# A change to a kernel

A Trainium2 kernel in Tile. Each change is traced through the code before it is run; then its result is given, and at the end why.

## The inputs

From the reference program:

~~~python
D_MODEL = 2048
BATCH = 1
SEQ = 512
DEPTH = 2
MIX_WIDTH = D_MODEL
EPS = 1e-6
BLOCK = 128
NEG = -1e30
SWA_WIDTH = MIX_WIDTH // 2
SWA_HEAD_DIM = 64
SWA_Q_HEADS = SWA_WIDTH // SWA_HEAD_DIM
SWA_KV_HEADS = 2
SWA_GROUP = SWA_Q_HEADS // SWA_KV_HEADS
WINDOW = 128
MLA_WIDTH = MIX_WIDTH - SWA_WIDTH
MLA_V_DIM = 128
MLA_HEADS = MLA_WIDTH // MLA_V_DIM
MLA_NOPE_DIM = 128
MLA_ROPE_DIM = 64
MLA_QK_DIM = MLA_NOPE_DIM + MLA_ROPE_DIM
Q_LORA_RANK = 384
KV_LORA_RANK = 256
ROPE_THETA = 10000.0
A_Q = SWA_Q_HEADS * SWA_HEAD_DIM
A_KV = SWA_KV_HEADS * SWA_HEAD_DIM
A_GATE = SWA_WIDTH
B_GATE = MLA_WIDTH
IN_WIDTH = A_Q + 2 * A_KV + A_GATE + Q_LORA_RANK + KV_LORA_RANK + MLA_ROPE_DIM + B_GATE
kernel_name = "hybrid_swa_sink_alibi_mla_gated_trunk"
_drawn_inputs = setup_inputs
def setup_inputs(seed: int = 0) -> dict:
    key = jax.random.key(seed)
    ks = jax.random.split(key, 11)
    f32 = jnp.float32
    x = jax.random.normal(ks[0], (BATCH, SEQ, D_MODEL), f32)
    attn_norm_g = 1.0 + 0.02 * jax.random.normal(ks[1], (DEPTH, D_MODEL), f32)
    w_in = jax.random.normal(ks[2], (DEPTH, D_MODEL, IN_WIDTH), f32) * D_MODEL ** -0.5
    swa_sinks = 0.5 * jax.random.normal(ks[3], (DEPTH, SWA_Q_HEADS), f32)
    q_a_norm_g = 1.0 + 0.02 * jax.random.normal(ks[4], (DEPTH, Q_LORA_RANK), f32)
    kv_a_norm_g = 1.0 + 0.02 * jax.random.normal(ks[5], (DEPTH, KV_LORA_RANK), f32)
    w_q_b = jax.random.normal(ks[6], (DEPTH, Q_LORA_RANK, MLA_HEADS * MLA_QK_DIM), f32) * Q_LORA_RANK ** -0.5
    w_kv_b = jax.random.normal(ks[7], (DEPTH, KV_LORA_RANK, MLA_HEADS * (MLA_NOPE_DIM + MLA_V_DIM)), f32) * KV_LORA_RANK ** -0.5
    w_out = jax.random.normal(ks[8], (DEPTH, MIX_WIDTH, D_MODEL), f32) * MIX_WIDTH ** -0.5
    final_norm_g = 1.0 + 0.02 * jax.random.normal(ks[9], (D_MODEL,), f32)
    return {"x": x, "attn_norm_g": attn_norm_g, "w_in": w_in, "swa_sinks": swa_sinks,
            "q_a_norm_g": q_a_norm_g, "kv_a_norm_g": kv_a_norm_g, "w_q_b": w_q_b,
            "w_kv_b": w_kv_b, "w_out": w_out, "final_norm_g": final_norm_g}
def setup_inputs(seed=0):
    import zlib
    import numpy as np
    out = dict(_drawn_inputs(seed))
    spreads = {}
    factors = {'attn_norm_g': 7.417,
     'swa_sinks': 11.348,
     'q_a_norm_g': 8.0,
     'kv_a_norm_g': 8.0,
     'final_norm_g': 7.753}
    for name, (base, spread) in spreads.items():
        noise = np.random.default_rng([zlib.crc32(name.encode()), seed]).standard_normal(out[name].shape)
        drawn = base * np.exp(spread * noise) if base else spread * noise
        out[name] = __import__('jax').numpy.asarray(drawn.astype(out[name].dtype))
    for name, factor in factors.items():
        out[name] = (out[name] * factor).astype(out[name].dtype)
    return out
~~~

## The kernel

This version passes the check below. Parts that the changes do not touch are left out, as marked.

~~~python
from contextlib import ExitStack
import numpy as np
import concourse.bass as bass
import concourse.tile as tile
from concourse import mybir
from concourse.masks import make_identity
from concourse._compat import with_exitstack
F32 = mybir.dt.float32
F32R = mybir.dt.float32r
I32 = mybir.dt.int32
AF = mybir.ActivationFunctionType
ALU = mybir.AluOpType
P = 128
D = 2048
S = 512
L = 2
NB = S // P
KT = D // P
EPS = 1e-6
NEG = -1e30
SWA_H = 16
SWA_D = 64
MLA_H = 8
QLR = 384
KVLR = 256
ROPE = 64
MLA_SCALE = 192 ** -0.5
SLOPES = [2.0 ** (-8.0 * (h + 1) / SWA_H) for h in range(SWA_H)]
NBLK = 83
WBUF = 4
RBUF = 3
AHEAD = 3
SAHEAD = 6
LAG = 14
TDMA = 3
NWARM = 3
RLEAD = 9
RSTEPS = (8, 3)
BLOCKS = {1: (0, 0), 2: (1, 0), 3: (1, 1)}
SUMS = {5: 0, 6: 1, 7: 2, 4: 3}
STAGE = {1: "A", 7: "A", 5: "B", 6: "B", 2: "D", 4: "D", 3: "C"}
FILLS = ([3, 6, 8, 8, 8, 8, 2, 2, 1, 4], [2, 4, 6, 9, 8, 7, 1, 4, 1, 4])
@with_exitstack
def trunk_kernel(ctx: ExitStack, tc, xT, x, g_in, w_lr, w_in, sinks, g_q, g_kv, w_qn, w_qr, w_kv, w_out, g_fin,
                 cos, sin, dist, tri, cmask, qscale, islope, out):
    nc = tc.nc
    const = ctx.enter_context(tc.tile_pool(name="const", bufs=1))
    blkp = ctx.enter_context(tc.tile_pool(name="blkp", bufs=NBLK))
    wp = ctx.enter_context(tc.tile_pool(name="wp", bufs=WBUF))
    small = ctx.enter_context(tc.tile_pool(name="small", bufs=6))
    rp = ctx.enter_context(tc.tile_pool(name="rp", bufs=1))
    dram = ctx.enter_context(tc.tile_pool(name="dram", bufs=1, space=bass.MemoryType.DRAM))
    psum = ctx.enter_context(tc.tile_pool(name="psum", bufs=8, space=bass.MemoryType.PSUM))
    def blk(dt=F32):
        return blkp.tile([P, S], dt, tag="blk", name="blk")
    def bank():
        return psum.tile([P, S], F32, tag="ps", name="ps")
    def sm4(n=NB):
        return small.tile([P, 8], F32, tag="sm", name="sm", bufs=32)[:, :n]
    def load_const(src, shape, name, eng=None):
        t = const.tile(shape, F32, name=name)
        (eng or nc.gpsimd).dma_start(t, src)
        return t
    g_in_sb = load_const(g_in, [P, L, KT], "g_in_sb", nc.sync)
    ident = const.tile([P, P], F32, name="ident")
    make_identity(nc, ident)
    ones = const.tile([P, P], F32, name="ones")
    nc.vector.memset(ones, 1.0)
    ones_r = const.tile([P, P], F32R, name="ones_r")
    nc.vector.tensor_copy(ones_r, ones)
    warm = const.tile([P, 1], F32, name="warm")
    nc.scalar.activation(warm, ones[:, 0:1], AF.Tanh)
    wsrc = blk()
    nc.vector.memset(wsrc, 0.0)
    wps = bank()
    for _ in range(NWARM):
        nc.tensor.matmul(wps, lhsT=ones, rhs=wsrc, start=True, stop=True)
    g_q_sb = load_const(g_q, [P, L, 3], "g_q_sb")
    g_kv_sb = load_const(g_kv, [P, L, 2], "g_kv_sb")
# ... lines 80 to 87 left out
    sdiv_sb = const.tile([P, L, SWA_H], F32, name="sdiv_sb")
    nc.vector.tensor_tensor(out=sdiv_sb, in0=sink_sb.rearrange("p (l h) -> p l h", l=L),
                            in1=isl_sb[:, None, :].broadcast_to([P, L, SWA_H]), op=ALU.mult)
    x_scr = dram.tile([S, D], F32, name="x_scr")
    t_scr = [dram.tile([4, 2, 4, P, 1024], F32, name=f"t_scr{l}") for l in range(L)]
    def split(src, hi, lo):
        nc.scalar.copy(hi, src)
        nc.vector.tensor_tensor(out=lo, in0=src, in1=hi.bitcast(F32), op=ALU.subtract)
    def split_scaled(src, g, hi, lo):
        nc.scalar.activation(hi, src, AF.Copy, scale=g)
        nc.vector.scalar_tensor_tensor(out=lo, in0=src, scalar=g, in1=hi.bitcast(F32), op0=ALU.mult, op1=ALU.subtract)
    def mm3(ps, lh, ll, rh, rl, first, last):
        nc.tensor.matmul(ps, lhsT=lh, rhs=rh, start=first, stop=False)
        nc.tensor.matmul(ps, lhsT=lh, rhs=rl, start=False, stop=False)
        nc.tensor.matmul(ps, lhsT=ll, rhs=rh, start=False, stop=last)
    def load_weight(src, n):
        raw = blk()
        nc.sync.dma_start(raw[:, :n], src)
        return raw, n
    def split_weight(rn):
        raw, n = rn
        hi, lo = blk(F32R), blk(F32R)
        split(raw[:, :n], hi[:, :n], lo[:, :n])
        return hi, lo
    def rsqrt(v, n):
        hx = sm4(n)
        nc.vector.tensor_scalar(out=hx, in0=v, scalar1=-0.5, scalar2=None, op0=ALU.mult)
        sh = small.tile([P, 8], I32, tag="shi", name="shi", bufs=2)[:, :n]
# ... lines 116 to 126 left out
    def token_sums(ps, col, accs, t0=0, n=NB):
        for tb in range(n):
            for i, a in enumerate(accs):
                nc.tensor.matmul(ps[:, col + tb:col + tb + 1], lhsT=a[:, (t0 + tb) * P:(t0 + tb + 1) * P], rhs=ones[:, 0:1],
                                 start=i == 0, stop=i == len(accs) - 1)
    def spread(r, n=NB):
        rh = small.tile([P, NB], F32R, tag="rh", name="rh", bufs=2)[:, :n]
# ... lines 134 to 144 left out
    def square_into(acc, src, first):
        if first:
            nc.scalar.activation(acc, src, AF.Square)
        else:
            sq = blk()[:, :src.shape[1]]
            nc.scalar.activation(sq, src, AF.Square)
            nc.gpsimd.tensor_tensor(out=acc, in0=acc, in1=sq, op=ALU.add)
    def mean_rsqrt(accs, t0=0, n=NB):
        ps = bank()
        token_sums(ps, 0, accs, t0, n)
        v = sm4(n)
        nc.vector.tensor_scalar(out=v, in0=ps[:, :n], scalar1=1.0 / D, scalar2=EPS, op0=ALU.mult, op1=ALU.add)
        return rsqrt(v, n)
    def root_rsqrt(v, n):
        t, y, a, b, y2, hx = (sm4(n) for _ in range(6))
        nc.scalar.activation(t, v, AF.Sqrt)
        nc.vector.tensor_scalar(out=hx, in0=v, scalar1=-0.5, scalar2=None, op0=ALU.mult)
        nc.vector.reciprocal(y, t)
        nc.vector.tensor_tensor(out=a, in0=y, in1=y, op=ALU.mult)
        nc.vector.tensor_tensor(out=b, in0=a, in1=hx, op=ALU.mult)
        nc.vector.scalar_tensor_tensor(out=y2, in0=b, scalar=1.5, in1=y, op0=ALU.add, op1=ALU.mult)
        return y2
    class Piece:
        def __init__(self, src, c, tile_):
            self.src, self.c, self.t = src, c, tile_
            self.hl = None
        def load(self):
            o = (self.c % 2) * 512
            if o == 0:
                raw = wp.tile([P, 1024], F32, tag="wraw", name="wraw", bufs=RBUF)
                nc.sync.dma_start(raw, self.src[self.c // 2])
                self.t.raw = raw
            else:
                raw = self.t.raw
            hi = wp.tile([P, 512], F32R, tag="whi", name="whi")
            lo = wp.tile([P, 512], F32R, tag="wlo", name="wlo")
            split(raw[:, o:o + 512], hi, lo)
            self.hl = (hi, lo)
        def ready(self):
            return all(self.t.acts[self.c * 4 + j] is not None for j in range(4))
        def step(self, j):
            kt = self.c * 4 + j
            hi, lo = self.hl
            s = slice(j * P, (j + 1) * P)
            a = self.t.acts[kt]
            if kt == 0:
                self.t.ps = bank()
            mm3(self.t.ps, hi[:, s], lo[:, s], a[0], a[1], kt == 0, kt == KT - 1)
            if kt == KT - 1:
                self.t.fin(self.t.ps)
        n = 4
        ahead = AHEAD
    class Dense:
        def __init__(self, acts, fin):
            self.acts, self.fin = acts, fin
        def pieces(self, src):
            return [Piece(src, c, self) for c in range(4)]
    class Low:
        n = 1
        ahead = AHEAD
        def __init__(self, l, kt, st, first, last):
            self.l, self.kt, self.st, self.first, self.last = l, kt, st, first, last
        def load(self):
            raw = wp.tile([P, 1024], F32, tag="wraw", name="wraw", bufs=RBUF)
            nc.sync.dma_start(raw[:, :704], w_lr[self.l, self.kt])
            hi, lo, hb, lb = (wp.tile([P, 512], F32R, tag=t, name=t) for t in ("whi", "wlo", "whi", "wlo"))
            split(raw[:, 0:512], hi, lo)
            nc.scalar.copy(hb[:, 0:192], raw[:, 512:704])
            nc.vector.tensor_tensor(out=lb[:, 0:128], in0=raw[:, 512:640], in1=hb[:, 0:128].bitcast(F32), op=ALU.subtract)
            nc.vector.tensor_tensor(out=hb[:, 192:256], in0=raw[:, 640:704], in1=hb[:, 128:192].bitcast(F32), op=ALU.subtract)
            self.hl = (hi, lo, hb, lb)
        def ready(self):
            return self.st["acts"][self.kt] is not None
        def step(self, j):
            st, kt = self.st, self.kt
            if self.first:
                st["ps"] = [bank() for _ in range(6)]
            hi, lo, hb, lb = self.hl
            ah, al = st["acts"][kt]
            ps = st["ps"]
            for i in range(4):
                s = slice(i * P, (i + 1) * P)
                mm3(ps[i], hi[:, s], lo[:, s], ah, al, self.first, self.last)
            mm3(ps[4], hb[:, :P], lb[:, :P], ah, al, self.first, self.last)
            nc.tensor.matmul(ps[5], lhsT=hb[:, P:2 * P], rhs=ah, start=self.first, stop=False)
            nc.tensor.matmul(ps[5], lhsT=hb[:, P:2 * P], rhs=al, start=False, stop=self.last)
    class Prod:
        n = 2
        ahead = SAHEAD
        def __init__(self, st, g, q, k, first, last, toks=(0, 1)):
            self.st, self.g, self.q, self.k, self.first, self.last, self.toks = st, g, q, k, first, last, toks
            self.n = len(toks)
            self.mate = None
            self.pair = False
            self.keep = False
        def src(self):
            st, g, kk = self.st, self.g, self.k // 2
            if self.q in BLOCKS:
                a, b = BLOCKS[self.q]
                return w_out[st.l, a, b, g, kk]
            return t_scr[st.l][SUMS[self.q], g, kk]
        def load(self):
            need(self.st, STAGE[self.q], self.k)
            o = (self.k % 2) * 512
            if self.mate is not None:
                raw = self.mate.raw
            else:
                raw = wp.tile([P, 1024], F32, tag="wraw", name="wraw", bufs=RBUF)
                if self.pair:
                    nc.sync.dma_start(raw, self.src())
                    self.raw = raw
                else:
                    nc.sync.dma_start(raw[:, o:o + 512], self.src()[:, o:o + 512])
            if self.keep or self.k % 2:
                hi, lo = blk(F32R), blk(F32R)
            else:
                hi = wp.tile([P, 512], F32R, tag="whi", name="whi")
                lo = wp.tile([P, 512], F32R, tag="wlo", name="wlo")
            split(raw[:, o:o + 512], hi, lo)
            self.hl = (hi, lo)
        def ready(self):
            return (self.q, self.k) in self.st.S
        def step(self, j):
            st, s = self.st, self.toks[j]
            new = self.first and self.q != 3
            if new:
                st.acc_ps[self.q, self.g, s] = bank()
            ps = st.acc_ps[5 if self.q == 3 else self.q, self.g, s]
            sh, sl = st.S[self.q, self.k]
            t = slice(s * P, (s + 1) * P)
            hi, lo = self.hl
            kw = dict(skip_group_check=True)
            nc.tensor.matmul(ps, lhsT=sh[:, t], rhs=hi, start=new, stop=False, **kw)
            nc.tensor.matmul(ps, lhsT=sh[:, t], rhs=lo, start=False, stop=False, **kw)
            nc.tensor.matmul(ps, lhsT=sl[:, t], rhs=hi, start=False, stop=self.last, **kw)
            if self.last:
                prod_fin(st, self.g, self.q, s)
    class Trans:
        n = 1
        ahead = AHEAD
        def __init__(self, st, kt):
            self.st, self.kt = st, kt
        def load(self):
            pass
        def ready(self):
            while late and not all((t, self.kt // 4) in self.st.xt for t in range(NB)):
                late.pop(0)[1]()
            return True
        def step(self, j):
            st, kt = self.st, self.kt
            c = (kt % 4) * P
            ps = bank()
            for t in range(NB):
                nc.tensor.transpose(ps[:, t * P:(t + 1) * P], st.xt[t, kt // 4][:, c:c + P], identity=ident)
            hi, lo = blk(F32R), blk(F32R)
            split_scaled(ps, g_in_sb[:, st.l, kt:kt + 1], hi, lo)
            st.acts[kt] = (hi, lo)
    stream = []
    pos = {"i": 0, "j": 0, "loaded": 0, "n": 0}
    late, tlist = [], [[] for _ in range(L)]
    def later(fn, lag=LAG):
        late.append((pos["n"] + lag, fn))
    def run_late(all_=False):
        while late and (all_ or late[0][0] <= pos["n"]):
            late.pop(0)[1]()
    def sums_after(l, t, n=TDMA):
        if tlist[l]:
            g = small.tile([P, 1], F32, tag="gate", name="gate", bufs=2)
            nc.gpsimd.tensor_tensor(out=g, in0=t[:, 0:1], in1=t[:, 0:1], op=ALU.add)
        for _ in range(min(n, len(tlist[l]))):
            tlist[l].pop(0)()
    def plan_sums(l):
        def cp(dst, src):
            tlist[l].append(lambda: nc.gpsimd.dma_start(dst, src))
        def add(dst, src):
            tlist[l].append(lambda: nc.gpsimd.dma_start(dst, src, accum_op=ALU.add, max_dma_last_dim=1024))
        t, b = t_scr[l], w_out[l]
        for g in range(2):
            for kk in range(4):
                cp(t[0, g, kk], b[0, 0, g, kk])
                cp(t[2, g, kk], b[0, 1, g, kk])
                add(t[0, g, kk], b[0, 1, g, kk])
                add(t[2, g, kk], b[1, 1, g, kk])
                cp(t[1, g, kk], t[0, g, kk])
                add(t[1, g, kk], b[1, 1, g, kk])
                cp(t[3, g, kk], t[1, g, kk])
                add(t[3, g, kk], b[1, 0, g, kk])
    def prefetch(upto):
        while pos["loaded"] < min(upto, len(stream)):
            stream[pos["loaded"]].load()
            pos["loaded"] += 1
    def fill(n):
        while n > 0 and pos["i"] < len(stream):
            it = stream[pos["i"]]
            if pos["j"] == 0:
                prefetch(pos["i"] + 1 + it.ahead)
            if not it.ready():
                return
            it.step(pos["j"])
            n -= 1
            pos["n"] += 1
            run_late()
            pos["j"] += 1
            if pos["j"] == it.n:
                pos["j"] = 0
                pos["i"] += 1
    def drain_to(index):
        while pos["i"] < index:
            before = (pos["i"], pos["j"])
            fill(1)
            assert (pos["i"], pos["j"]) != before
    class Layer:
        pass
    def new_layer(l):
        st = Layer()
        st.l = l
        st.acts = [None] * KT
        st.low = {"acts": st.acts}
        st.ys, st.s12, st.S, st.want, st.done = {}, {}, {}, [], set()
        st.acc_ps, st.a, st.u, st.v, st.xt, st.ot, st.xv = {}, {}, {}, {}, {}, {}, {}
        st.q, st.ga, st.gb, st.w = {}, {}, {}, {}
        return st
    layers = [new_layer(l) for l in range(L)]
    def kv_fin(st, which):
        def fin(ps):
            t = blk()
            nc.vector.tensor_tensor(out=t, in0=ps, in1=st.R, op=ALU.mult)
            st.kv[which] = t
            sums_after(st.l, t)
        return fin
    def q_fin(st, p):
        def fin(ps):
            qt = blk()
            nc.vector.scalar_tensor_tensor(out=qt, in0=ps, scalar=qsc_sb[:, p:p + 1], in1=st.R, op0=ALU.mult, op1=ALU.mult)
            r = []
            for e in range(2):
                t = blk(F32R)
                o, x_ = e * 64, (1 - e) * 64
                nc.scalar.copy(t[o:o + 64], qt[o:o + 64])
                nc.vector.tensor_tensor(out=t[x_:x_ + 64], in0=qt[o:o + 64], in1=t[o:o + 64].bitcast(F32), op=ALU.subtract)
                r.append(t)
            st.q[p] = r
            sums_after(st.l, qt)
        return fin
    def gate_fin(st, d, i):
        def fin(ps):
            gz = blk()
            nc.vector.scalar_tensor_tensor(out=gz, in0=ps, scalar=0.5, in1=st.R, op0=ALU.mult, op1=ALU.mult)
            gt = blk()
            nc.scalar.activation(gt, gz, AF.Tanh)
            nc.vector.scalar_tensor_tensor(out=gt, in0=gt, scalar=1.0, in1=gz, op0=ALU.add, op1=ALU.mult)
            d[i] = gt
            sums_after(st.l, gt)
        return fin
    H = 256
    def need(st, stage, k):
        if (stage, k) not in st.done and (stage, k) not in st.want:
            st.want.append((stage, k))
            build(st)
    def build(st):
        for key in list(st.want):
            stage, k = key
            y0, y1 = st.ys.get(2 * k), st.ys.get(2 * k + 1)
            if stage == "A" and y0 is not None:
                hi, lo = blk(F32R), blk(F32R)
                split(y0, hi, lo)
                st.S[1, k] = (hi[:, :H], lo[:, :H])
                st.S[7, k] = (hi[:, H:], lo[:, H:])
            elif stage == "B" and y0 is not None and y1 is not None:
                s = blk()
                nc.vector.scalar_tensor_tensor(out=s[:, H:], in0=y0[:, H:], scalar=-1.0, in1=y1[:, H:],
                                               op0=ALU.mult, op1=ALU.subtract)
                nc.vector.tensor_tensor(out=s[:, :H], in0=s[:, H:], in1=y0[:, :H], op=ALU.add)
                hi, lo = blk(F32R), blk(F32R)
                split(s, hi, lo)
                st.s12[k] = s
                st.S[5, k] = (hi[:, :H], lo[:, :H])
                st.S[6, k] = (hi[:, H:], lo[:, H:])
            elif stage == "D" and y1 is not None:
                hi, lo = blk(F32R), blk(F32R)
                split(y1, hi, lo)
                st.S[2, k] = (hi[:, :H], lo[:, :H])
                st.S[4, k] = (hi[:, H:], lo[:, H:])
            elif stage == "C" and k in st.s12:
                s = st.s12[k]
                nc.vector.tensor_tensor(out=s[:, H:], in0=s[:, H:], in1=y1[:, :H], op=ALU.add)
                hl = blk(F32R)
                split(s[:, H:], hl[:, :H], hl[:, H:])
                st.S[3, k] = (hl[:, :H], hl[:, H:])
            else:
                continue
            st.want.remove(key)
            st.done.add(key)
    def put_y(st, j, y):
        if j % 2 == 0:
            nc.vector.tensor_tensor(out=y[:, H:], in0=y[:, :H], in1=y[:, H:], op=ALU.subtract)
        st.ys[j] = y
        build(st)
    def prod_fin(st, g, q, s):
        ps = st.acc_ps[q, g, s] if q != 3 else st.acc_ps[5, g, s]
        key = g, s
        if q in (1, 7):
            t = blk()
            nc.scalar.copy(t, ps)
            (st.a if q == 1 else st.v)[key] = t
        elif q == 6:
            u, v, c = blk(), st.v[key], blk()
            nc.vector.tensor_tensor(out=u, in0=ps, in1=st.a[key], op=ALU.add)
            nc.vector.tensor_tensor(out=v, in0=u, in1=v, op=ALU.add)
            nc.vector.tensor_tensor(out=c, in0=st.acc_ps[5, g, s], in1=v, op=ALU.subtract)
            st.u[key] = u
            emit(st, 2 + s, 2 + g, c)
            if g == 1 and st.l == L - 1:
                nc.vector.tensor_tensor(out=u, in0=u, in1=st.xv.pop(s), op=ALU.subtract)
        elif q == 2:
            a = st.a.pop(key)
            nc.vector.tensor_tensor(out=a, in0=ps, in1=a, op=ALU.add)
            emit(st, s, g, a)
        elif q == 4:
            v = st.v.pop(key)
            nc.vector.tensor_tensor(out=v, in0=ps, in1=v, op=ALU.add)
            emit(st, 2 + s, g, v)
        elif q == 3:
            u = st.u.pop(key)
            nc.vector.tensor_tensor(out=u, in0=ps, in1=u, op=ALU.subtract)
            emit(st, s, 2 + g, u)
    def xsrc(st, t, f):
        return (x if st.l == 0 else x_scr)[t * P:(t + 1) * P, f * S:(f + 1) * S]
    def emit(st, t, f, c):
        l = st.l
        if not st.ot:
            st.ss = small.tile([P, 4 * NB], F32, tag="ss", name="ss", bufs=2)
        st.ot[t, f] = None
        last = l == L - 1 and f == 3 and t < 2
        if not last:
            nc.gpsimd.dma_start(c, xsrc(st, t, f), accum_op=ALU.add)
        def rest():
            sq = blk()
            nc.scalar.activation(sq, c, AF.Square, accum_out=st.ss[:, t * 4 + f:t * 4 + f + 1])
            if l < L - 1:
                nc.sync.dma_start(x_scr[t * P:(t + 1) * P, f * S:(f + 1) * S], c)
                layers[l + 1].xt[t, f] = c
                return
            if t == 1 and not last:
                nc.vector.tensor_tensor(out=c, in0=c, in1=st.gf[f], op=ALU.mult)
            st.ot[t, f] = c
            if all(st.ot.get((t, i)) is not None for i in range(4)):
                finish(st, t)
        if last:
            rest()
        else:
            later(rest)
    def finish(st, t):
# ... lines 498 to 503 left out
        for f in (3, 0, 1, 2):
            c = st.ot[t, f]
            if f == 3 or t != 1:
                nc.vector.scalar_tensor_tensor(out=c, in0=c, scalar=r, in1=st.gf[f], op0=ALU.mult, op1=ALU.mult)
            elif f > 0:
                nc.scalar.activation(c, c, AF.Copy, scale=r)
            else:
                nc.vector.tensor_scalar(out=c, in0=c, scalar1=r, scalar2=None, op0=ALU.mult)
            (nc.scalar if t == 1 and f in (1, 2) else nc.sync).dma_start(out[t * P:(t + 1) * P, f * S:(f + 1) * S], c)
    def out_items(st):
        def seq(g, q, ks, **kw):
            return [Prod(st, g, q, k, k == 0, k == 7, **kw) for k in ks]
        r = seq(0, 1, range(7)) + seq(1, 1, range(7)) + seq(0, 1, [7]) + seq(1, 1, [7])
        for q in (7, 5, 6, 2, 4):
            for g in range(2):
                r += seq(g, q, range(8))
        tail = seq(0, 3, range(8))
        if st.l < L - 1:
            tail += seq(1, 3, range(8))
            for n, kt in enumerate(range(8)):
                tail.insert(len(tail) - 8 + n, Trans(layers[st.l + 1], kt))
        else:
            h0, h1 = (seq(1, 3, range(8), toks=(s,)) for s in range(2))
            for a, b in zip(h0, h1):
                a.keep = True
                b.load = (lambda a=a, b=b: setattr(b, "hl", a.hl))
            link(h0)
            tail += h0 + h1
        r += tail
        link([a for a in r if isinstance(a, Prod) and len(a.toks) == 2])
        return r
    def link(items):
        for a, b in zip(items, items[1:]):
            if (a.g, a.q) == (b.g, b.q) and a.k % 2 == 0 and b.k == a.k + 1:
                a.pair, b.mate = True, a
    marks = {}
    for l in range(L):
        st = layers[l]
        for kt in range(KT):
            if l > 0 and kt < 8:
                stream.append(Trans(st, kt + 8))
            stream.append(Low(l, kt, st.low, kt == 0, kt == KT - 1))
        marks[l, "low"] = len(stream)
        plan_sums(l)
        st.kv = {}
        for which, t in (("k", 8), ("v", 9)):
            stream += Dense(st.acts, kv_fin(st, which)).pieces(w_in[l, t])
            marks[l, which] = len(stream)
        order = [("q", 0)]
        for i in range(8):
            if i < 7:
                order.append(("q", i + 1))
            order += [("ga", i), ("gb", i)]
        for kind, i in order:
            fin = q_fin(st, i) if kind == "q" else gate_fin(st, getattr(st, kind), i)
            t = {"q": i, "ga": 10 + i, "gb": 18 + i}[kind]
            stream += Dense(st.acts, fin).pieces(w_in[l, t])
            marks[l, kind, i] = len(stream)
        stream += out_items(st)
        marks[l, "out"] = len(stream)
    def low_rank(st):
        l = st.l
        ps = st.low["ps"]
        craw, accs = [], []
        for i in range(5):
            c = blk()
            nc.vector.tensor_copy(c, ps[i])
            craw.append(c)
            if i in (0, 3):
                a = blk()
                accs.append(a)
                nc.scalar.activation(a, ps[i], AF.Square)
            else:
                square_into(accs[-1], ps[i], False)
        krp = ps[5]
        kra, krb = blk(), blk()
# ... lines 580 to 596 left out
        for a, (idx, gs) in enumerate(((range(3), g_q_sb), (range(3, 5), g_kv_sb))):
            fp = spread(f8r[:, a * NB:(a + 1) * NB])
            for n, i in enumerate(idx):
                c = craw[i]
                nc.vector.scalar_tensor_tensor(out=c, in0=c, scalar=gs[:, l, n:n + 1], in1=fp, op0=ALU.mult, op1=ALU.mult)
                hi, lo = blk(F32R), blk(F32R)
                split(c, hi, lo)
                chat.append((hi, lo))
        st.qhat, st.kvhat = chat[:3], chat[3:]
        nc.vector.tensor_tensor(out=kra[0:64], in0=kra[0:64], in1=st.R[0:64], op=ALU.mult)
# ... lines 607 to 618 left out
        st.kr = (krh, krl, kr0)
    def swa_kv(st):
        kt_sb = st.kv["k"]
        st.KH, st.KL = [], []
        for g in range(2):
# ... lines 624 to 627 left out
            for o in (0, 64):
                nc.vector.tensor_tensor(out=kl[o:o + 64], in0=src, in1=kh[g * 64:g * 64 + 64].bitcast(F32), op=ALU.subtract)
            st.KH.append(kh)
            st.KL.append(kl)
        st.K0 = blk(F32R)
        for g in range(2):
            for i, k in enumerate((st.KH[g], st.KL[g])):
                nc.scalar.copy(st.K0[:, g * 256 + i * P:g * 256 + (i + 1) * P], k[:, :P].bitcast(F32))
    def swa_v(st):
# ... lines 637 to 640 left out
        VS = []
        for hb in range(2):
            vs = blk(F32R)
            vv = vs.rearrange("p (b c) -> p b c", c=P)
            src = vps[:, hb * 256:(hb + 1) * 256].rearrange("p (b c) -> p b c", c=64)
            split(src, vv[:, :, 0:64], vv[:, :, 64:128])
            VS.append(vv)
        st.VS = VS
    def swa_scores(st, p, e):
        l, g, h = st.l, p // 4, 2 * p + e
        q = st.q[p][e]
        mx = sm4()
        pr = [blk(), blk()]
        pv = []
        for hb in range(2):
            sp = bank()
            todo = []
            for q2 in range(2):
                qb = hb * 2 + q2
                n = 128 if qb == 0 else 256
                off = 0 if q2 == 0 else (128 if hb == 0 else 256)
                k0 = 0 if qb == 0 else (qb - 1) * P
                o = sp[:, q2 * 256:(q2 + 1) * 256]
                ql = q[:, qb * P:(qb + 1) * P]
                if qb == 0:
                    nc.tensor.matmul(o, lhsT=ql, rhs=st.K0[:, g * 256:(g + 1) * 256], start=True, stop=True)
                    todo.append((qb, n, o, pr[hb][:, off:off + n]))
                    continue
                nc.tensor.matmul(o, lhsT=ql, rhs=st.KH[g][:, k0:k0 + n], start=True, stop=False)
                nc.tensor.matmul(o, lhsT=ql, rhs=st.KL[g][:, k0:k0 + n], start=False, stop=True)
                todo.append((qb, n, o, pr[hb][:, off:off + n]))
            for qb, n, o, pt in todo:
                bias = dist_sb[:, 256 - n:]
                if qb == 0:
                    nc.vector.tensor_tensor(out=pt, in0=o[:, :P], in1=bias, op=ALU.add)
                    o, bias = o[:, P:], pt
                nc.vector.tensor_tensor_reduce(out=pt, in0=o, in1=bias, scale=1.0,
                                               scalar=sdiv_sb[:, l, h:h + 1], op0=ALU.add, op1=ALU.max,
                                               accum_out=mx[:, qb:qb + 1])
                pv.append(pt)
        return pv, mx, pr
    def swa_softmax(st, p, e, pm):
        l, h = st.l, 2 * p + e
        pv, mx, pr = pm
        nb, sm, es, rc = (sm4() for _ in range(4))
        nc.vector.tensor_scalar(out=nb, in0=mx, scalar1=-SLOPES[h], scalar2=None, op0=ALU.mult)
        for qb in range(NB):
            nc.scalar.activation(pv[qb], pv[qb], AF.Exp, bias=nb[:, qb:qb + 1], scale=SLOPES[h],
                                 accum_out=sm[:, qb:qb + 1])
        nc.scalar.activation(es, nb, AF.Exp, bias=sink_sb[:, l * SWA_H + h:l * SWA_H + h + 1])
        nc.vector.tensor_tensor(out=sm, in0=sm, in1=es, op=ALU.add)
        nc.vector.reciprocal(rc, sm)
        c = blk()
        nc.vector.tensor_tensor(out=c[:, P:2 * P], in0=pv[1][:, :P], in1=pv[1][:, P:], op=ALU.add)
        both = pr[1].rearrange("p (q h c) -> p q h c", h=2, c=P)
        nc.vector.tensor_tensor(out=c[:, 2 * P:].rearrange("p (q c) -> p q c", c=P), in0=both[:, :, 0, :],
                                in1=both[:, :, 1, :], op=ALU.add)
        nc.scalar.activation(c[:, :P], pv[0], AF.Copy, scale=rc[:, 0:1])
        c3 = c[:, P:].rearrange("p (q c) -> p q c", c=P)
        nc.vector.tensor_tensor(out=c3, in0=c3, in1=rc[:, 1:, None].broadcast_to([P, 3, P]), op=ALU.mult)
        return c
# ... lines 702 to 736 left out
    def mla_weights(st, h):
        l, hp = st.l, h // 2
        raw = {}
        if h % 2 == 0:
            raw["qr"] = load_weight(w_qr[l, hp], 384)
        raw["qn"] = load_weight(w_qn[l, h], 384)
        if h % 2 == 0:
            raw["k"] = load_weight(w_kv[l, 0, hp], 512)
            raw["v"] = load_weight(w_kv[l, 1, hp], 512)
        for n, rn in raw.items():
            yield
            st.w[n] = split_weight(rn)
# ... lines 749 to 760 left out
        st.qrs = []
# ... lines 762 to 777 left out
        hi, lo = blk(F32R), blk(F32R)
        split(ps, hi, lo)
        st.vtok.append((hi, lo))
    def mla_q(st):
        nh, nl = st.w["qn"]
        ps = bank()
        for k in range(3):
            c = slice(k * P, (k + 1) * P)
            mm3(ps, nh[:, c], nl[:, c], st.qhat[k][0], st.qhat[k][1], k == 0, k == 2)
        qh, ql = blk(F32R), blk(F32R)
        split(ps, qh, ql)
        return qh, ql
    def mla_k(st, e):
        kw = st.w["k"]
        ps = bank()
        for k in range(2):
            c = slice(k * 256 + e * P, k * 256 + (e + 1) * P)
            mm3(ps, kw[0][:, c], kw[1][:, c], st.kvhat[k][0], st.kvhat[k][1], k == 0, k == 1)
        kh, kl = blk(F32R), blk(F32R)
        split(ps, kh, kl)
        k0 = blk(F32R)
        split(ps[:, :P], k0[:, :P], k0[:, P:2 * P])
        return kh, kl, k0
# ... lines 801 to 813 left out
    def mla_scores(st, h, qk, e):
        qh, ql, kh, kl, k0 = qk
        krh, krl, kr0 = st.kr
        qr = st.qrs[e]
        mx = sm4()
        pa, pb, pc = blk(), blk(), blk()
        pv = [pa[:, :128], pb[:, :256], pa[:, 128:512], pc]
        for qb in range(NB):
            n = (qb + 1) * P
            c = slice(qb * P, (qb + 1) * P)
            if qb == 0:
                o = bank()[:, :2 * P]
                nc.tensor.matmul(o, lhsT=qh[:, c], rhs=k0[:, :2 * P], start=True, stop=False)
                nc.tensor.matmul(o, lhsT=qr[:, c], rhs=kr0[:, :2 * P], start=False, stop=False)
                nc.tensor.matmul(o[:, :P], lhsT=ql[:, c], rhs=k0[:, :P], start=False, stop=True)
                nc.vector.tensor_tensor(out=pv[0], in0=o[:, :P], in1=cmask_sb[:, S - P:], op=ALU.add)
                nc.vector.tensor_tensor_reduce(out=pv[0], in0=o[:, P:], in1=pv[0], scale=1.0, scalar=-3e38,
                                               op0=ALU.add, op1=ALU.max, accum_out=mx[:, 0:1])
                continue
            o = bank()[:, :n]
            mm3(o, qh[:, c], ql[:, c], kh[:, :n], kl[:, :n], True, False)
            nc.tensor.matmul(o, lhsT=qr[:, c], rhs=krh[:, :n], start=False, stop=False)
            nc.tensor.matmul(o, lhsT=qr[:, c], rhs=krl[:, :n], start=False, stop=True)
            nc.vector.tensor_tensor_reduce(out=pv[qb], in0=o, in1=cmask_sb[:, S - n:], scale=1.0, scalar=-3e38,
                                           op0=ALU.add, op1=ALU.max, accum_out=mx[:, qb:qb + 1])
        return pv, mx
    def mla_softmax(pm):
        pv, mx = pm
        nb, sm, rc = (sm4() for _ in range(3))
        nc.vector.tensor_scalar(out=nb, in0=mx, scalar1=-MLA_SCALE, scalar2=None, op0=ALU.mult)
        for qb in range(NB):
            nc.scalar.activation(pv[qb], pv[qb], AF.Exp, bias=nb[:, qb:qb + 1], scale=MLA_SCALE,
                                 accum_out=sm[:, qb:qb + 1])
        nc.vector.reciprocal(rc, sm)
        for qb in range(NB):
            if qb % 2:
                nc.scalar.activation(pv[qb], pv[qb], AF.Copy, scale=rc[:, qb:qb + 1])
            else:
                nc.vector.tensor_scalar(out=pv[qb], in0=pv[qb], scalar1=rc[:, qb:qb + 1], scalar2=None, op0=ALU.mult)
        return pv
    def mla_transpose(pv):
        r = {}
        for bank_ in ((0,), (1, 3), (2,)):
# ... lines 857 to 859 left out
            for kb in bank_:
                for qb in range(kb, NB):
                    nc.tensor.transpose(tp[:, off + (qb - kb) * P:off + (qb - kb + 1) * P],
                                        pv[qb][:, kb * P:(kb + 1) * P], identity=ident)
                spans.append((kb, off, (NB - kb) * P))
                off += (NB - kb) * P
            th, tl = blk(F32R), blk(F32R)
            split(tp[:, :off], th[:, :off], tl[:, :off])
            for kb, o_, w in spans:
                r[kb] = (th[:, o_:o_ + w], tl[:, o_:o_ + w])
        return r
    def mla_av(st, h, vtok, pt):
        e = h % 2
        av = bank()
        for n, kb in enumerate((0, 1, 3, 2)):
            vh_, vl_ = vtok[kb // 2]
            c = slice((kb % 2) * 256 + e * P, (kb % 2) * 256 + (e + 1) * P)
            mm3(av[:, kb * P:], vh_[:, c], vl_[:, c], pt[kb][0], pt[kb][1], n == 0, n == 3)
        return av
    def gated(av, gt):
        y = blk()
        nc.vector.tensor_tensor(out=y, in0=av, in1=gt, op=ALU.mult)
        return y
    layers[0].acc = blk()
    def load_x(kt):
        xt = blk()
        nc.sync.dma_start(xt, xT[:, kt, :])
        hi, lo = blk(F32R), blk(F32R)
        split_scaled(xt, g_in_sb[:, 0, kt:kt + 1], hi, lo)
        square_into(layers[0].acc, xt, kt == 0)
        layers[0].acts[kt] = (hi, lo)
    for kt in range(KT):
        load_x(kt)
        if kt < 2:
            prefetch(kt + 1)
        elif kt % 2:
            drain_to(kt // 2)
    for l in range(L):
        st = layers[l]
        def residual_rms():
            if l == 0:
                r = mean_rsqrt([st.acc])
            else:
                s = layers[l - 1].ss.rearrange("p (t f) -> p t f", f=4)
                s2, s1, v = sm4(8), sm4(), sm4()
# ... lines 905 to 911 left out
            st.R = rp.tile([P, S], F32, tag="R", name="R")
# ... lines 913 to 916 left out
        if l > 0:
            drain_to(marks[l, "low"] - RLEAD)
            residual_rms()
        drain_to(marks[l, "low"])
        lr = low_rank(st)
        wg = mla_weights(st, 0)
        next(lr)
        if l == 0:
            fill(4)
            residual_rms()
        drain_to(marks[l, "k"])
        swa_kv(st)
        next(wg)
        fill(4)
        next(lr)
        drain_to(marks[l, "v"])
        next(wg)
        fill(4)
# ... lines 935 to 937 left out
        next(wg)
        fill(3)
        next(wg)
        fill(3)
        next(wg, None)
        drain_to(marks[l, "q", 0])
        fill(4)
        qk = mla_proj(st, 0, 3)
        fill(2)
        for i in range(8):
            e2 = i % 2
            F = FILLS[e2]
            wg = mla_weights(st, i + 1) if i < 7 else iter(())
            next(wg, None)
            pm0 = swa_scores(st, i, 0)
            fill(F[0])
            pm1 = swa_scores(st, i, 1)
            c0 = swa_softmax(st, i, 0, pm0)
            fill(F[1])
            c1 = swa_softmax(st, i, 1, pm1)
            mpm = mla_scores(st, i, qk, e2)
            vtok = st.vtok
            fill(F[2])
            mla_softmax(mpm)
            pt = [swa_transpose((c0, c1), 0)]
            fill(F[3])
            pt.append(swa_transpose((c0, c1), 1))
            fill(F[4])
            next(wg, None)
            yt = blk()
            swa_av(st, i, 0, pt, yt)
            fill(F[5])
            next(wg, None)
            swa_av(st, i, 1, pt, yt)
            drain_to(marks[l, "ga", i])
            y = blk()
            nc.vector.tensor_tensor(out=y, in0=yt, in1=st.ga.pop(i), op=ALU.mult)
            put_y(st, 2 * i, y)
            fill(F[6])
            next(wg, None)
            mpt = mla_transpose(mpm[0])
            fill(F[7])
            next(wg, None)
# ... lines 981 to 983 left out
            av = mla_av(st, i, vtok, mpt)
            drain_to(marks[l, "gb", i])
            put_y(st, 2 * i + 1, gated(av, st.gb.pop(i)))
            st.q.pop(i)
        if l == L - 1:
            st.gf = []
            for f in range(4):
                t = blk()
                nc.sync.dma_start(t, g_fin[f * S:(f + 1) * S].rearrange("(o c) -> o c", o=1).broadcast_to([P, S]))
                st.gf.append(t)
            for s in range(2):
                t = blk()
                nc.sync.dma_start(t, xsrc(st, s, 3))
                st.xv[s] = t
        drain_to(marks[l, "out"])
        if l == L - 1:
            run_late(True)
def _constants():
    f = np.float32
# ... lines 1003 to 1023 left out
    def tiles(w):
        n = w.shape[2] // P
        return c(w.reshape(L, 2, 8, P, n, P).transpose(0, 4, 1, 3, 2, 5).reshape(L, n, 2, P, 8 * P))
# ... lines 1027 to 1047 left out
def kernel(**inputs):
    import concourse.bacc as bacc
    from concourse.bass_utils import run_bass_kernel_spmd
    arrays = _layout(**{k: np.asarray(v) for k, v in inputs.items()})
    arrays.update(_constants())
    nc = bacc.Bacc("TRN2", target_bir_lowering=False, num_devices=1)
    feed, args = {}, []
    for name, a in arrays.items():
        feed[f"in_{name}"] = a
        args.append(nc.dram_tensor(f"in_{name}", a.shape, mybir.dt.from_np(a.dtype), kind="ExternalInput").ap())
    out = nc.dram_tensor("out_x", (S, D), F32, kind="ExternalOutput").ap()
    with tile.TileContext(nc) as tc:
        trunk_kernel(tc, *args, out)
    r = run_bass_kernel_spmd(nc, [feed], core_ids=[0])
# ... lines 1062 to 1064 left out
~~~

## The check

Each version is built for the chip and then run in the instruction-level simulator with its race detector on. The run must end, and the outputs must be finite and agree with the reference within bounds. A version can fail by a data race, a semaphore race, a deadlock, NaN or inf, wrong values, a read of memory that it has not written, or a refusal by the build. The simulator fills memory that was never written with NaN and refuses most reads of bytes that still belong to an earlier tile. Tile gives a tile its slot at its first write; tiles of one tag take their slots in the order in which the code first writes them, while other ready work may be reordered; a deadlock over slots is found when the kernel is built.

## Change 1, to the kernel above

~~~diff
--- before.py
+++ after.py
@@ -32,7 +32,8 @@
 AHEAD = 3
 SAHEAD = 6
 LAG = 14
-TDMA = 3
+FETCH = 12
+TDMA = (3, 3, 4)
 NWARM = 3
 RLEAD = 9
 RSTEPS = (8, 3)
@@ -234,8 +235,6 @@
         def __init__(self, st, g, q, k, first, last, toks=(0, 1)):
             self.st, self.g, self.q, self.k, self.first, self.last, self.toks = st, g, q, k, first, last, toks
             self.n = len(toks)
-            self.mate = None
-            self.pair = False
             self.keep = False
         def src(self):
             st, g, kk = self.st, self.g, self.k // 2
@@ -243,24 +242,19 @@
                 a, b = BLOCKS[self.q]
                 return w_out[st.l, a, b, g, kk]
             return t_scr[st.l][SUMS[self.q], g, kk]
+        def fetch(self):
+            o = (self.k % 2) * 512
+            self.raw = blk()
+            nc.sync.dma_start(self.raw, self.src()[:, o:o + 512])
         def load(self):
             need(self.st, STAGE[self.q], self.k)
-            o = (self.k % 2) * 512
-            if self.mate is not None:
-                raw = self.mate.raw
-            else:
-                raw = wp.tile([P, 1024], F32, tag="wraw", name="wraw", bufs=RBUF)
-                if self.pair:
-                    nc.sync.dma_start(raw, self.src())
-                    self.raw = raw
-                else:
-                    nc.sync.dma_start(raw[:, o:o + 512], self.src()[:, o:o + 512])
+            raw = self.raw
             if self.keep or self.k % 2:
                 hi, lo = blk(F32R), blk(F32R)
             else:
                 hi = wp.tile([P, 512], F32R, tag="whi", name="whi")
                 lo = wp.tile([P, 512], F32R, tag="wlo", name="wlo")
-            split(raw[:, o:o + 512], hi, lo)
+            split(raw, hi, lo)
             self.hl = (hi, lo)
         def ready(self):
             return (self.q, self.k) in self.st.S
@@ -300,19 +294,19 @@
             split_scaled(ps, g_in_sb[:, st.l, kt:kt + 1], hi, lo)
             st.acts[kt] = (hi, lo)
     stream = []
-    pos = {"i": 0, "j": 0, "loaded": 0, "n": 0}
+    pos = {"i": 0, "j": 0, "loaded": 0, "fetched": 0, "n": 0}
     late, tlist = [], [[] for _ in range(L)]
     def later(fn, lag=LAG):
         late.append((pos["n"] + lag, fn))
     def run_late(all_=False):
         while late and (all_ or late[0][0] <= pos["n"]):
             late.pop(0)[1]()
-    def sums_after(l, t, n=TDMA):
+    def sums_after(l, t, n):
         if tlist[l]:
             g = small.tile([P, 1], F32, tag="gate", name="gate", bufs=2)
-            nc.gpsimd.tensor_tensor(out=g, in0=t[:, 0:1], in1=t[:, 0:1], op=ALU.add)
+            tc.keep_in_program_order(nc.gpsimd.tensor_tensor(out=g, in0=t[:, 0:1], in1=t[:, 0:1], op=ALU.add))
         for _ in range(min(n, len(tlist[l]))):
-            tlist[l].pop(0)()
+            tc.keep_in_program_order(tlist[l].pop(0)())
     def plan_sums(l):
         def cp(dst, src):
             tlist[l].append(lambda: nc.gpsimd.dma_start(dst, src))
@@ -320,16 +314,28 @@
             tlist[l].append(lambda: nc.gpsimd.dma_start(dst, src, accum_op=ALU.add, max_dma_last_dim=1024))
         t, b = t_scr[l], w_out[l]
         for g in range(2):
-            for kk in range(4):
-                cp(t[0, g, kk], b[0, 0, g, kk])
-                cp(t[2, g, kk], b[0, 1, g, kk])
-                add(t[0, g, kk], b[0, 1, g, kk])
-                add(t[2, g, kk], b[1, 1, g, kk])
-                cp(t[1, g, kk], t[0, g, kk])
-                add(t[1, g, kk], b[1, 1, g, kk])
-                cp(t[3, g, kk], t[1, g, kk])
-                add(t[3, g, kk], b[1, 0, g, kk])
+            for k2 in range(2):
+                two = [(g, k2 * 2 + i) for i in range(2)]
+                for c in two:
+                    cp(t[(2, *c)], b[(0, 1, *c)])
+                    cp(t[(0, *c)], b[(0, 0, *c)])
+                for c in two:
+                    add(t[(2, *c)], b[(1, 1, *c)])
+                    add(t[(0, *c)], b[(0, 1, *c)])
+                for c in two:
+                    cp(t[(1, *c)], t[(0, *c)])
+                for c in two:
+                    add(t[(1, *c)], b[(1, 1, *c)])
+                for c in two:
+                    cp(t[(3, *c)], t[(1, *c)])
+                for c in two:
+                    add(t[(3, *c)], b[(1, 0, *c)])
     def prefetch(upto):
+        while pos["fetched"] < min(upto + FETCH, len(stream)):
+            it = stream[pos["fetched"]]
+            if isinstance(it, Prod):
+                it.fetch()
+            pos["fetched"] += 1
         while pos["loaded"] < min(upto, len(stream)):
             stream[pos["loaded"]].load()
             pos["loaded"] += 1
@@ -370,7 +376,6 @@
             t = blk()
             nc.vector.tensor_tensor(out=t, in0=ps, in1=st.R, op=ALU.mult)
             st.kv[which] = t
-            sums_after(st.l, t)
         return fin
     def q_fin(st, p):
         def fin(ps):
@@ -384,7 +389,6 @@
                 nc.vector.tensor_tensor(out=t[x_:x_ + 64], in0=qt[o:o + 64], in1=t[o:o + 64].bitcast(F32), op=ALU.subtract)
                 r.append(t)
             st.q[p] = r
-            sums_after(st.l, qt)
         return fin
     def gate_fin(st, d, i):
         def fin(ps):
@@ -394,11 +398,15 @@
             nc.scalar.activation(gt, gz, AF.Tanh)
             nc.vector.scalar_tensor_tensor(out=gt, in0=gt, scalar=1.0, in1=gz, op0=ALU.add, op1=ALU.mult)
             d[i] = gt
-            sums_after(st.l, gt)
         return fin
     H = 256
     def need(st, stage, k):
         if (stage, k) not in st.done and (stage, k) not in st.want:
+            if stage in ("B", "C"):
+                for i in (k, k + 1):
+                    if i < 8 and (stage + "0", i) not in st.done and (stage + "0", i) not in st.want:
+                        st.want.append((stage + "0", i))
+                        build(st)
             st.want.append((stage, k))
             build(st)
     def build(st):
@@ -410,14 +418,15 @@
                 split(y0, hi, lo)
                 st.S[1, k] = (hi[:, :H], lo[:, :H])
                 st.S[7, k] = (hi[:, H:], lo[:, H:])
-            elif stage == "B" and y0 is not None and y1 is not None:
+            elif stage == "B0" and y0 is not None and y1 is not None:
                 s = blk()
                 nc.vector.scalar_tensor_tensor(out=s[:, H:], in0=y0[:, H:], scalar=-1.0, in1=y1[:, H:],
                                                op0=ALU.mult, op1=ALU.subtract)
                 nc.vector.tensor_tensor(out=s[:, :H], in0=s[:, H:], in1=y0[:, :H], op=ALU.add)
+                st.s12[k] = s
+            elif stage == "B" and ("B0", k) in st.done:
                 hi, lo = blk(F32R), blk(F32R)
-                split(s, hi, lo)
-                st.s12[k] = s
+                split(st.s12[k], hi, lo)
                 st.S[5, k] = (hi[:, :H], lo[:, :H])
                 st.S[6, k] = (hi[:, H:], lo[:, H:])
             elif stage == "D" and y1 is not None:
@@ -425,9 +434,11 @@
                 split(y1, hi, lo)
                 st.S[2, k] = (hi[:, :H], lo[:, :H])
                 st.S[4, k] = (hi[:, H:], lo[:, H:])
-            elif stage == "C" and k in st.s12:
+            elif stage == "C0" and ("B", k) in st.done:
                 s = st.s12[k]
                 nc.vector.tensor_tensor(out=s[:, H:], in0=s[:, H:], in1=y1[:, :H], op=ALU.add)
+            elif stage == "C" and ("C0", k) in st.done:
+                s = st.s12[k]
                 hl = blk(F32R)
                 split(s[:, H:], hl[:, :H], hl[:, H:])
                 st.S[3, k] = (hl[:, :H], hl[:, H:])
@@ -447,6 +458,8 @@
             t = blk()
             nc.scalar.copy(t, ps)
             (st.a if q == 1 else st.v)[key] = t
+        elif q == 5 and st.l == L - 1 and key == (0, 0):
+            tc.keep_in_program_order(nc.scalar.activation(warm, ones[:, 0:1], AF.Sqrt))
         elif q == 6:
             u, v, c = blk(), st.v[key], blk()
             nc.vector.tensor_tensor(out=u, in0=ps, in1=st.a[key], op=ALU.add)
@@ -527,15 +540,10 @@
             for a, b in zip(h0, h1):
                 a.keep = True
                 b.load = (lambda a=a, b=b: setattr(b, "hl", a.hl))
-            link(h0)
+                b.fetch = lambda: None
             tail += h0 + h1
         r += tail
-        link([a for a in r if isinstance(a, Prod) and len(a.toks) == 2])
         return r
-    def link(items):
-        for a, b in zip(items, items[1:]):
-            if (a.g, a.q) == (b.g, b.q) and a.k % 2 == 0 and b.k == a.k + 1:
-                a.pair, b.mate = True, a
     marks = {}
     for l in range(L):
         st = layers[l]
@@ -950,12 +958,15 @@
             wg = mla_weights(st, i + 1) if i < 7 else iter(())
             next(wg, None)
             pm0 = swa_scores(st, i, 0)
+            sums_after(l, pm0[1], TDMA[0])
             fill(F[0])
             pm1 = swa_scores(st, i, 1)
+            sums_after(l, pm1[1], TDMA[1])
             c0 = swa_softmax(st, i, 0, pm0)
             fill(F[1])
             c1 = swa_softmax(st, i, 1, pm1)
             mpm = mla_scores(st, i, qk, e2)
+            sums_after(l, mpm[1], TDMA[2])
             vtok = st.vtok
             fill(F[2])
             mla_softmax(mpm)
~~~

### Trace

1. Hunks in order.
- Constants: `FETCH = 12`; `TDMA` becomes a tuple (3, 3, 4).
- `Prod`: `mate`/`pair` go. New `fetch` puts a [P,512] half row into a `blk()` tile (tag "blk", 83 slots) instead of "wraw"; `load` splits it.
- `sums_after`: `n` is required; the gate and the DMAs are wrapped in `tc.keep_in_program_order`.
- `plan_sums`: the same sums in another order, over DRAM tiles `t_scr`.
- `prefetch`: fetches `Prod` items up to `upto + FETCH`.
- `kv_fin`, `q_fin`, `gate_fin`: calls to `sums_after` go.
- `need`/`build`: B becomes B0+B, C becomes C0+C, with one k of lookahead.
- `prod_fin`: a dummy Sqrt into `warm`.
- `out_items`: `link` goes; `b.fetch` is a no-op.
- Main loop: three `sums_after` calls per trip, on `mx` tiles.

2. `plan_sums` arithmetic. For each pair: t2 = b01 then +b11; t0 = b00 then +b01; t1 = t0 then +b11; t3 = t1 then +b10. Both orders give the same sums. `two` is (g,0),(g,1) then (g,2),(g,3). Per pair 4+4+2+2+2+2 = 16 DMAs, four pairs, 64 in all. The lambdas bind `dst` and `src` as arguments of `cp`/`add`, so no late binding. Each dependent DMA follows its producer in the code, on tracked DRAM tiles. Closed.

3. Are all sums issued before a fetch reads `t_scr`? A trip issues 3+3+4 = 10, so 60 after trip i=5, and in i=6 the second call reaches 64. The stream per layer after the low part is 104 pieces (k, v, 8 q, 8 ga, 8 gb, 4 each) of 4 steps, 416 steps. Out items begin at index 104; the first 16 are q=1, which read `w_out`. The first q=7 item is index 120. With a `Piece` current, `upto` = i+4 and fetching covers index i+15; with the first `Prod` current (i=104) it covers 122. So `t_scr` is first read at step 416. Trip i=6 starts near step 363, and its second call comes after only `fill(3)`. All 64 precede. Closed by `sums_after(l, pm1[1], TDMA[1])`.

4. Gate operands. `pm0[1]` and `mpm[1]` are `mx`, an SBUF `sm4()`; column 0 is written through `accum_out`, which is `mx[:, qb:qb+1]` for qb=0 in `swa_scores` and `mx[:, 0:1]` in `mla_scores`. GpSimd reads SBUF only, which the Trainium skill's GPSIMD page allows. Closed. What `keep_in_program_order` returns or checks is not printed; the DMA lambdas do return the call's result.

5. Stages. `need("B", 0)` puts B0 0, B0 1, then B 0; B tests `("B0", k) in st.done`. For k=7 the guard `i < 8` stops 8. If y15 is missing, B0 and B stay in `want` in that order and `put_y` builds them. B reads `st.s12[k]` before C0 rewrites `s[:, H:]`, since C0 tests `("B", k)`. Values are unchanged. Closed.

6. `warm`: [P,1], no reader, sqrt(1). The `elif` for q=5 takes no other case's branch. Half o = (k%2)*512 matches the old unpaired load. `h1` uses `a.hl`, whose tiles are kept blks. Closed.

7. Do the fetched raws fit the "blk" slots? A raw lives from `fetch` to its `load`, up to 12 items later. Out index 104 is fetched once i+15 ≥ 104, so from i=89, step 356; one more every 4 steps. The first `load` of a `Prod` needs i+3 ≥ 104, i=101, step 404. So up to 12 raws are held, and none is freed before step 404.

8. Position in trip i=6. `drain_to(marks[l, "gb", 5])` gives at least 32+16+288 = 336 at its start. Fills F[0..5] = 3+6+8+8+8+8 = 41 give 377, and F[6], F[7] = 2+2 give at least 381. Raws then: 356, 360, ..., 380, at least 7; with the 54 or more steps done before the loop rather than 48, more.

9. Other blk tiles whose last reader is later in the code, after `mla_transpose` in i=6:
- `acts`: 32, needed until gb 7, step 416.
- `qhat` 6 and `kvhat` 4, for head 7's projection.
- `ys`: 13 (12 plus the one just put).
- `vtok`: two (hi, lo) pairs, 4, read by `mla_av`.
- `st.w["k"]` 2, `st.w["qn"]` 2.
- `st.q[7]`: 2, step 352 passed.
- `mpt`: three (th, tl), 6.
- `VS` 2, `K0` 1.

That is 32+10+13+4+4+2+6+3 = 74. `KH`/`KL` (2, those of g = 1), `kr` (3) and `qrs[1]` (1) are used by i=7 too; their allocations are left out, but full-size tiles of this form are made by `blk` elsewhere. With them, 80. `mla_proj` (left out) must then make qh, ql through `mla_q`, whose matmuls are the last readers of `qhat` and qn.

10. 80 is within 83 in the passing code. Trip i=5, however, gives about 86 if the next `vtok` and qk are all made before `mla_av`. So some of the left-out tiles are not in this tag, or the order inside lines 981 to 983 differs, or readers later in the code are reordered ahead: an overcount of about 3. Corrected, the passing code sits near 79 to 83 in these trips, with little slack.

11. Adding the raws: the printed tiles alone are 74+7 = 81 or more, with none of `KH`, `KL`, `kr`, `qrs` counted. With those 6, the total is at least 87. The fetch DMA, or a tile of `mla_transpose`/`mla_q` after it, asks for a slot. All held tiles wait for readers later in the code: the raws for `load` at step 404, `acts` for gb 7, `ys` for stage A. First writes of the tag go in code order, so those readers' own new tiles come later. No slot frees. This suspicion does not close.

12. Would trip i=7 alone fit? Its `qhat`, `kvhat` and weights are gone: 32+7+3+14+4+5+1 = 66, plus 5 score tiles, 71, plus 12 raws = 83. So 12 looks sized for i=7; the raws, however, start before i=7, while the low-rank tiles are still held.

13. SBUF space: no pool grows. PSUM use is unchanged. The fetch DMA on the sync queue has only earlier producers.

14. Weighing. Values, sum order and DRAM reads close. The fault met first is slot exhaustion of tag "blk" in trip i=6 of layer 0, a cycle found at build. It rests partly on left-out allocations, so some chance of fitting remains. The forecast is a deadlock over slots.

Verdict before the run: it deadlocks (chance of passing: 33 in 100).

### Result

The version deadlocked.

~~~text
DeadlockException: Deadlock detected!
Tile blk_4772 (needed by I-4775, InstTensorCopy from kernel.py::95) is waiting for a slot of tag 'blk' (without tag= or offset=, a tile's tag is its name) of pool 'blkp' (bufs=83); all of that tag's slots are held by blk_1038, blk_1041, blk_1068, blk_1069, blk_1073, blk_1074, blk_1078, blk_1079, blk_1094, blk_1095, blk_1099, blk_1100, blk_1109, blk_1110, blk_1115, blk_122, blk_123, blk_140, blk_141, blk_160, blk_161, blk_169, blk_170, blk_1731, blk_1846, blk_2217, blk_223, blk_224, blk_232, blk_233, blk_2421, blk_269, blk_270, blk_278, blk_279, blk_2801, blk_2916, blk_315, blk_316, blk_324, bl [cut]
Tile whi_4964 (needed by I-4966, InstTensorCopy from kernel.py::95) is waiting for a slot of tag 'whi' (without tag= or offset=, a tile's tag is its name) of pool 'wp' (bufs=4); all of that tag's slots are held by whi_4848, whi_4866, whi_4902, whi_4925.
Tile wraw_7047 (needed by I-7048, InstDMACopy from kernel.py::210) is waiting for a slot of tag 'wraw' (without tag= or offset=, a tile's tag is its name) of pool 'wp' (bufs=3); all of that tag's slots are held by wraw_6916, wraw_6942, wraw_6968.
If the tiles on a line above must be live at the same time, raise bufs= for their tag or give some of them another tag.
  line 1070, in kernel: with tile.TileContext(nc) as tc:
~~~

## Trying a fix

Steps 7 to 11 found this fault. All 83 slots of 'blk' are held when blk_4772, the TensorCopy at line 95 in split, needs one; the holder list is cut. Early raws must stay out until the low-rank tiles and score operands have had their last readers.

~~~diff
--- before.py
+++ after.py
@@ -33,5 +33,5 @@
 SAHEAD = 6
 LAG = 14
-FETCH = 12
+FETCH = 8
 TDMA = (3, 3, 4)
 NWARM = 3
@@ -295,5 +295,5 @@
             st.acts[kt] = (hi, lo)
     stream = []
-    pos = {"i": 0, "j": 0, "loaded": 0, "fetched": 0, "n": 0}
+    pos = {"i": 0, "j": 0, "loaded": 0, "fetched": 0, "fetch": 0, "n": 0}
     late, tlist = [], [[] for _ in range(L)]
     def later(fn, lag=LAG):
@@ -332,5 +332,5 @@
                     add(t[(3, *c)], b[(1, 0, *c)])
     def prefetch(upto):
-        while pos["fetched"] < min(upto + FETCH, len(stream)):
+        while pos["fetched"] < min(upto + pos["fetch"], len(stream)):
             it = stream[pos["fetched"]]
             if isinstance(it, Prod):
@@ -968,4 +968,5 @@
             mpm = mla_scores(st, i, qk, e2)
             sums_after(l, mpm[1], TDMA[2])
+            pos["fetch"] = FETCH if i == 7 else 0
             vtok = st.vtok
             fill(F[2])
~~~

No raw is fetched early in trip i=6, so its slot demand is close to that of the passing kernel. Fetching opens after the last mla_scores, near step 400. At index 103 about 70 other blk tiles are live, including the first S tiles, so 8 or 9 raws reach about 79 of 83. The out stages have more room. The left-out tiles of swa_transpose and swa_av are the remaining risk, with an unseen fault behind the deadlock. Chance of passing: 77 in 100.

The patched version passed the check.

The patched version passed, so the deadlock is gone for the check; it was not run on a chip. The patch cures the fault. It gives up the early fetch in trip i=6 and four items of depth. No run tested the gate or the 8 alone, so "must stay out until" is unproven: a shallower ungated fetch may also fit. "near step 400" and "about 79 of 83" rest on left-out lines.

## Why change 1 failed

Slots are taken at first write in code order, as the check's text says, and a full tag is a deadlock when the holders' remaining readers wait for the blocked tile or for work behind it. `fetch` put each raw half row in "blk", with its only reader in `Prod.load`, behind the blocked tile. Before the change, raws went to "wraw", outside the tag, and were split in the `load` that wrote them or, for the second half of a pair, in the mate's `load`.

On a chip. The build stops while the instructions are being ordered, so no program exists and nothing reaches a chip.

The trace in hindsight. The forecast was right, by the real cause. Steps 7, 8 and 11 decided it: item 104 is fetched at piece 89 and loaded at 101, and the lower bound 336+41+4 = 381 gives at least seven raws. One figure is low: step 7's "up to 12 raws are held" should be 13, since the fetch loop in `prefetch` runs before the load loop, so at piece 101 items 104 to 116 are all held. The forecast does not rest on it, because it uses the 7 or more raws of trip i=6.

Steps 9 and 10 rested on left-out lines: the size of `mla_proj`'s demand and "an overcount of about 3" were estimates. blk_1109, blk_1110 and blk_1115 fit `kr`'s three tiles (likely), supporting its place in the tag. That trip i=6 was the trip stays likely; the patched version, which holds the early fetch back until after `mla_scores` of i=7, agrees with it but also lowers the depth. Step 12's "12 looks sized for i=7" is a guess: the patched version ran with 8, so no run tested it, and with 13 raws its sum of 83 is 84.

To carry over. When a prefetch moves its landing tiles into a tag shared with long-lived tiles, count the steps from fetch to load and add those tiles to the tag's live count in every trip in which they are held. The sum, with the next request, must stay within `bufs` where the last readers of the held tiles wait for that request or for work behind it, since such a tile frees no slot for it.
